# A change to a kernel

A Trainium2 kernel in raw Bass. Each change is traced through the code before it is run; then its result is given, and at the end why.

## The inputs

From the reference program:

~~~python
D_MODEL = 1024
BATCH = 1
SEQ = 256
DEPTH = 1
DEC_BATCH = 1
DEC_SEQ = 1024
PAST_LEN = 128
N_META = 16
RWKV_HEADS = 8
RWKV_HEAD_DIM = 64
RWKV_WIDTH = RWKV_HEADS * RWKV_HEAD_DIM
DIFF_HEADS = 4
DIFF_QK_DIM = 64
DIFF_V_DIM = 2 * DIFF_QK_DIM
DIFF_WIDTH = DIFF_HEADS * DIFF_V_DIM
MIX_WIDTH = RWKV_WIDTH + DIFF_WIDTH
DIFF_QK_WIDTH = DIFF_HEADS * 2 * DIFF_QK_DIM
IN_WIDTH = 3 * RWKV_WIDTH + 2 * DIFF_QK_WIDTH + DIFF_WIDTH
DECAY_LORA = 64
AAA_LORA = 64
GATE_LORA = 160
CONV_WIDTH = 3
ROPE_THETA = 500000.0
ROPE_DIMS = DIFF_QK_DIM // 4
D_FF = -(-8 * D_MODEL // (3 * 256)) * 256
Q_BLOCK = 128
NORM_EPS = 1e-6
GN_EPS = 64e-5
DECAY_SCALE = math.exp(-0.5)
kernel_name = "hymba_rwkv7_diffattn_encoder"
~~~

The reference program's inputs, by name, type and shape:

~~~text
x_prompt: float32 [1, 256, 1024]
x_sample: float32 [1, 1024, 1024]
meta_tokens: float32 [16, 1024]
ln1_g: float32 [1, 1024]
w_in: float32 [1, 1024, 3072]
conv_rkv: float32 [1, 3, 1536]
mix_w: float32 [1, 2, 1024]
mix_a: float32 [1, 2, 1024]
mix_g: float32 [1, 1024]
decay_w0: float32 [1, 2, 512]
decay_w1: float32 [1, 2, 1024, 64]
decay_w2: float32 [1, 2, 64, 512]
aaa_a0: float32 [1, 2, 512]
aaa_a1: float32 [1, 2, 1024, 64]
aaa_a2: float32 [1, 2, 64, 512]
gate_g1: float32 [1, 1024, 160]
gate_g2: float32 [1, 160, 512]
k_k: float32 [1, 512]
k_a: float32 [1, 512]
r_k: float32 [1, 8, 64]
lnx_g: float32 [1, 512]
lnx_b: float32 [1, 512]
q_norm_g: float32 [1, 64]
k_norm_g: float32 [1, 64]
diff_lambdas: float32 [1, 4, 64]
subln_g: float32 [1, 128]
w_out: float32 [1, 1024, 1024]
ln2_g: float32 [1, 1024]
w_gate: float32 [1, 1024, 2816]
w_up: float32 [1, 1024, 2816]
w_down: float32 [1, 2816, 1024]
~~~

## The kernel

This version passes the check below. Parts that the changes do not touch are left out, as marked.

~~~python
import math
from contextlib import ExitStack
import numpy as np
import concourse.bass as bass
from concourse import mybir
from concourse.alu_op_type import AluOpType as ALU
F32 = mybir.dt.float32
F32R = mybir.dt.float32r
ACT = mybir.ActivationFunctionType
AX_X = mybir.AxisListType.X
ds = bass.ds
P = 128
D = 1024
META = 16
LEN_A, LEN_B = META + 256, META + 1024
TOK = LEN_A + LEN_B
# ... lines 17 to 19 left out
OUT_TILES = 10
# ... lines 21 to 29 left out
FT = RW // P
HEADS = 4
# ... lines 32 to 37 left out
BLK = 32
# ... lines 39 to 41 left out
EACH = 2 * FT
# ... lines 43 to 72 left out
        lo = BLK * (n // 2) + 2 * (n % 2)
# ... lines 74 to 77 left out
        before = s[:, None] < t[None, :] if d == 0 else s[:, None] > t[None, :]
# ... lines 79 to 113 left out
class Ctx(ExitStack):
# ... lines 115 to 117 left out
    def sb(self, name, shape, dtype=F32):
        return self.enter_context(self.nc.sbuf_tensor(f"{self.stage}_{name}", list(shape), dtype))
# ... lines 120 to 122 left out
        return self.enter_context(self.nc.sbuf_tensor(f"{self.stage}_{name}", list(shape), dtype, side="right"))
    def sem(self, name):
        self.sems.append(self.nc.alloc_semaphore(name=f"{self.stage}_{name}"))
        return self.sems[-1]
# ... lines 127 to 133 left out
    def place(self, sem):
        return [i for i, own in enumerate(self.sems) if own is sem][0]
class Chain:
    def __init__(self, eng, sem, base=0):
        self.eng, self.sem, self.base, self.n = eng, sem, base, 0
# ... lines 139 to 148 left out
        last = nc.tensor.matmul(out[:, w * head.shape[1]:(w + 1) * head.shape[1]], squares[:, w * P:(w + 1) * P], head,
                                start=True, stop=True)
# ... lines 151 to 154 left out
        last = nc.tensor.matmul(out[:, w * P:w * P + tn], values[:, w * P:(w + 1) * P], ident[:, 0:tn],
                                start=True, stop=True)
# ... lines 157 to 165 left out
def norm_project_prep(nc, g):
# ... lines 167 to 185 left out
    UNITS_OF = [(f, s) for f in range(FT) for s in range(len(SEGS))]
    NU = len(UNITS_OF)
# ... lines 188 to 197 left out
    with Ctx(nc, "pj") as c:
# ... lines 199 to 217 left out
        q, rows, kk, kds, bon = (late.sb(n, (P, 512)) for n in ("q", "rows", "kk", "kds", "bon"))
        sg, av, cs, ex, kd = (slots(n) for n in ("sg", "av", "cs", "ex", "kd"))
        tot, st = late.sb("tot", (P, 2, 512 // CH)), late.sb("st", (P, 2, 2 * 512 // P))
# ... lines 221 to 276 left out
        with nc.Block() as block:
# ... lines 278 to 405 left out
            def _(pe):
# ... lines 407 to 459 left out
                def decays(u, d):
# ... lines 461 to 470 left out
                    for ps, rows, sem in ((psw, HALVES[0], w_prod), (psa, HALVES[1], a_prod)):
# ... lines 472 to 520 left out
            def _(act):
# ... lines 522 to 530 left out
                def high_part(t):
                    act.wait_ge(taken, 2 * t + 2)
                    nc.scalar.copy(g.nh[:, :, t * P:(t + 1) * P], nt[t % 2]).then_inc(high, 1)
                def cut_weights(p):
# ... lines 535 to 537 left out
                    nc.scalar.copy(line(w[p % 2][0]), line(packed[p % 2])).then_inc(cut_high, 1)
                def copy_out(i):
# ... lines 540 to 545 left out
                    nc.scalar.copy(raw[p % 2][:, CUTS[n]:CUTS[n + 1]], acc[bank_of(i)][:, 0:widths[n]]).then_inc(copied, 1)
# ... lines 547 to 563 left out
                def keep_low_rank(n):
                    act.wait_ge(used, KT * (n + 1))
                    nc.scalar.copy(partial[:, 0:widths[n]], quarter_ps[:, 0:widths[n]]).then_inc(partial_kept, 1)
                    keep_rows(hidg[:, 0, :], gate_ps, slice(0, P), ACT.Sigmoid, n).then_inc(gate_kept, 1)
# ... lines 568 to 571 left out
                def keep_fold(n):
                    act.wait_ge(folded, n + 1)
                    keep_rows(hidg[:, 1, :], quarter_ps, slice(0, BLK), ACT.Sigmoid, n).then_inc(fold_kept, 1)
# ... lines 575 to 582 left out
                def root_k(u):
                    act.wait_ge(floored, u + 1)
                    nc.scalar.activation(st[:, 0, 0:width(u) // HD], st[:, 0, 0:width(u) // HD], ACT.Sqrt).then_inc(k_rooted, 1)
                def to_rows(u):
# ... lines 587 to 589 left out
                    nc.scalar.copy(span(rows, u).rearrange("p (a b) -> p a b", b=HD), wide(st[:, 1, 0:width(u) // HD], 2, (P, width(u) // HD, HD))).then_inc(in_rows, 1)
# ... lines 591 to 682 left out
            def _(dve):
# ... lines 684 to 697 left out
                def remainder(t):
                    dve.wait_ge(high, t + 1)
                    at = slice(t * P, (t + 1) * P)
                    tt(g.nl[:, :, at], nt[t % 2], g.nh[:, :, at].bitcast(F32), ALU.subtract).then_inc(rest, 1)
                def rest_of_weights(p):
                    dve.wait_ge(cut_high, p + 1)
                    tt(line(w[p % 2][1]), line(packed[p % 2]), line(w[p % 2][0]).bitcast(F32), ALU.subtract).then_inc(cut_rest, 1)
# ... lines 705 to 730 left out
                def mixes(item):
                    n, kt = ITEMS[item]
                    dve.wait_ge(neared, item + 1)
                    for i, (name, d) in enumerate(KINDS):
# ... lines 735 to 738 left out
                def convolve(p):
# ... lines 740 to 746 left out
                    for lo, ln, _p in SEQS:
                        nc.vector.scalar_tensor_tensor(
                            out=mixed[s][:, lo + 1:lo + ln], in0=raw[s][:, lo:lo + ln - 1], scalar=tap(0),
                            in1=mixed[s][:, lo + 1:lo + ln], op0=ALU.mult, op1=ALU.add).then_inc(chain, 1)
                    dve.wait_ge(chain, 3 * p + 3)
                    for lo, ln, _p in SEQS:
                        last = nc.vector.scalar_tensor_tensor(
                            out=mixed[s][:, lo:lo + ln - 1], in0=raw[s][:, lo + 1:lo + ln], scalar=tap(2),
                            in1=mixed[s][:, lo:lo + ln - 1], op0=ALU.mult, op1=ALU.add)
                    last.then_inc(conved, 1)
                def floor(u):
# ... lines 758 to 760 left out
                    nc.vector.tensor_scalar(st[:, 0, 0:width(u) // HD], psq[:, 0:width(u) // HD], 1e-24, None, ALU.max).then_inc(floored, 1)
                def invert_k(u):
# ... lines 763 to 765 left out
                    nc.vector.reciprocal(st[:, 1, 0:width(u) // HD], st[:, 0, 0:width(u) // HD]).then_inc(k_inverted, 1)
# ... lines 767 to 769 left out
                def to_come(u):
                    c3 = chunked(cs[1], u)
                    dve.wait_ge(scanned, 2 * u + 2)
                    tt(chunked(ex[1], u), c3[:, :, CH - 1:CH].to_broadcast([P, count(u), CH]), c3, ALU.subtract).then_inc(mirrored, 1)
# ... lines 774 to 807 left out
                def unit(u):
# ... lines 809 to 827 left out
                    if u + 1 < NU:
                        floor(u + 1)
                    operands(u, 0)
                    if u + 1 < NU:
# ... lines 832 to 880 left out
                        invert_k(0)
                    if i in w1_at:
                        unit(w1_at[i])
                bonus_of(NU - 1)
def chunk_at(d, n):
    return n if d == 0 else CHUNKS - 1 - n
HALVES = (slice(0, CH), slice(CH, P))
QUADS = tuple(slice(BLK * q, BLK * (q + 1)) for q in range(P // BLK))
PTOK8 = TOK // (2 * len(QUADS))
BANK_CUTS = sorted({PTOK8 * n for n in range(2 * len(QUADS) + 1)} | set(range(0, TOK, 512)))
def steps_of(grp):
# ... lines 892 to 898 stand in the diff
    chained = Chain(pool, chain)
    nc.gpsimd.memset(inv[:, :, :, :], 0.0).then_inc(chain, 1)
    chained.n += 1
    pool.wait_ge(chain, chained.n)
    chained(nc.gpsimd.memset(inv[:, :, :, :].rearrange("p a i j -> p a (i j)")[:, :, ::BLK + 1], 1.0))
    for lo in range(0, NG, PAIR):
        grp = slice(lo, lo + PAIR)
        for j in range(BLK - 1):
            rows, cols = BLK - 1 - j, j + 1
            shape = [P, PAIR, rows, cols]
            part = tmp[:, :, 0:rows * cols].rearrange("p a (i m) -> p a i m", m=cols)
            under = inv[:, grp, j + 1:BLK, 0:cols]
            chained(nc.gpsimd.tensor_tensor(part, at[:, grp, j, j + 1:BLK].unsqueeze(3).to_broadcast(shape),
                                            inv[:, grp, j, 0:cols].unsqueeze(2).to_broadcast(shape), ALU.mult))
            chained(nc.gpsimd.tensor_tensor(under, under, part, ALU.add))
LOADED = (slice(1, 5), slice(3, 7))
R_AT, I_AT = (1, 6), (0, 7)
def chunk_ops(eng, g, to, d, x, n):
    us, lo = slice(x * FT, (x + 1) * FT), chunk_at(d, n) * 4 * CH
    rows = g.sx[d, :, HALVES[x], :].rearrange("f p w -> p f w")
    return eng.dma_start(to[HALVES[d], us, LOADED[d], :].rearrange("p u x t -> p u (x t)"), rows[:, :, lo:lo + 4 * CH])
def chunk_v(eng, g, to, d, n):
    at = chunk_at(d, n) * FT * CH
    return eng.dma_start(to[HALVES[1 - d], d, :, :].rearrange("p (x f) t -> p x (f t)", x=2),
                         g.vt_dram[:, at:at + FT * CH].rearrange("(x t) w -> t x w", x=2))
def scaled_identity(nc, g, to, d, n):
    rows = HALVES[d]
# ... lines 926 to 928 left out
    b, lo, hi, _q = OUT_ORDER[w]
    return eng.dma_start(to, g.w_out[lo * P:hi * P, b * 512:(b + 1) * 512].rearrange("(k p) n -> p k n", p=P))
OUT_ORDER = [(b, ks, ks + 2, q) for q, (b, lo) in enumerate(((0, KT // 2), (1, KT // 2), (0, 0), (1, 0))) for ks in (lo, lo + 2)]
WEIGHTS_AHEAD = 4
def chunks_and_mix(nc, g):
    LAST, FIRSTS = CHUNKS - 1, CHUNKS // 2
    TILES, PAIRS = FIRSTS, EACH // 2
    READY = TILES - 2
    GROUPS = ((3, ((512, 896, -5 * META),)),
              (6, ((PAD_B + META, 512, -5 * META), (896, 1088, -5 * META))),
              (11, ((META, LEN_A, -META), (1088, PAD_B + LEN_B, -5 * META))))
# ... lines 940 to 943 left out
    g.z_stores = 16 * sum(len(runs) for _m, runs in GROUPS)
# ... lines 945 to 947 left out
    with Ctx(nc, "ch") as c:
# ... lines 949 to 971 left out
        st, scale = c.sb("st", (P, 2, TILES, EACH)), c.sb("scale", (P, TILES, EACH))
# ... lines 973 to 980 left out
        two_chunks = lambda m: slice(TILES - 1 - m, TILES + 1 + m, 2 * m + 1)
# ... lines 982 to 986 left out
        CHAN, TOKS = HALVES, HALVES[::-1]
        RAI = (slice(0, 3), slice(5, 8))
        KB = slice(3, 5)
# ... lines 990 to 994 left out
        with nc.Block() as block:
            @block.sync
            def _(sp):
# ... lines 998 to 1017 left out
                for n in range(CHUNKS):
# ... lines 1019 to 1027 left out
                    if n in BONUS_AT:
# ... lines 1029 to 1033 left out
                        sp.dma_start(g.bon[HALVES[i % 2], k, :], g.bonus[row:row + CH, :]).then_inc(bonus_in, 16)
# ... lines 1035 to 1042 left out
                for sem in g.heads_stored:
                    sp.wait_ge(sem, 16 * (HEADS // 2))
# ... lines 1045 to 1058 left out
            def _(pe):
                mm = nc.tensor.matmul
# ... lines 1061 to 1201 left out
            def _(act):
                copy = nc.scalar.copy
                def keep_bst(d, n):
# ... lines 1205 to 1207 left out
                    copy(flat(bst[d][n % 2][:, :, :]), from_state[d][:, :]).then_inc(bst_copied[d], 1)
                def keep_u(d, n):
# ... lines 1210 to 1212 left out
                    copy(flat(vs[n % 3][CHAN[d], d, :, :]), to_state[d][CHAN[d], :]).then_inc(u_copied[d], 1)
# ... lines 1214 to 1247 left out
                def root(b):
                    lo, hi = BATCHES[b]
                    act.wait_ge(floored, b + 1)
                    nc.scalar.activation(st[:, 1, lo:hi, :], st[:, 0, lo:hi, :], ACT.Sqrt).then_inc(rooted, 1)
# ... lines 1252 to 1269 left out
            def _(dve):
# ... lines 1271 to 1305 left out
                for n in range(CHUNKS):
# ... lines 1307 to 1314 left out
                    if n == FIRSTS:
                        for sem in g.heads_stored:
                            dve.wait_ge(sem, 16 * (HEADS // 2))
# ... lines 1318 to 1327 left out
                def invert(b):
                    lo, hi = BATCHES[b]
                    dve.wait_ge(rooted, b + 1)
                    nc.vector.reciprocal(scale[:, lo:hi, :], st[:, 1, lo:hi, :]).then_inc(inverted, 1)
# ... lines 1332 to 1378 left out
def solve_and_attention_in(nc, g):
    TILES, BANKS, SLOTS = 2 * HEADS, 3, 3
    PAIRS_N = CHUNKS // 2
    with Ctx(nc, "sa") as c:
# ... lines 1383 to 1387 left out
        st = [c.sb(f"st{s}", (P, PTOK8)) for s in range(2)]
        rows = [c.sb(f"rows{s}", (P, PTOK8)) for s in range(2)]
# ... lines 1390 to 1411 left out
        heads_in = [c.sem(f"heads_in{h}") for h in range(HEADS)]
# ... lines 1413 to 1428 left out
        with nc.Block() as block:
            @block.sync
            def _(sp):
# ... lines 1432 to 1461 left out
                def load_heads(h):
                    row = (5 * FT + h) * P
                    sp.dma_start(head_rows[h][:, 0:TOK], g.proj[row:row + P, :]).then_inc(heads_in[h], 16)
# ... lines 1465 to 1506 left out
                g.solve_stored = [(sem, n) for sems, n in ((c.lend(below_stored), 32 * (NG // 2)), (c.lend(v_stored), 16 * (len(RANGES) // 2)))
# ... lines 1508 to 1514 left out
            def _(pe):
# ... lines 1516 to 1536 left out
                def part(n):
# ... lines 1538 to 1542 left out
                    for u in range(2 * FT):
                        for d in range(2):
                            left, right = (ab[m % SLOTS][d][HALVES[x], u // FT, u % FT, i, :] for i in range(2))
                            last = nc.tensor.matmul(bank[HALVES[d], u * CH:(u + 1) * CH], left, right, start=True, stop=True)
                    last.then_inc(products, 1)
                def turn_heads(h):
# ... lines 1549 to 1553 left out
                    for w, (t0, tn) in enumerate(VTILES):
                        last = nc.tensor.transpose(head_bank(h)[0:tn, w * P:(w + 1) * P], head_rows[h][:, t0:t0 + tn], ident[:, :])
                    last.then_inc(heads_turned, 1)
                def turn_v(r):
# ... lines 1558 to 1562 left out
                    for q in range((hi - lo) * FT):
                        at, f = q // FT * CH, q % FT
                        for h in HALVES:
# ... lines 1566 to 1571 left out
                for t in range(TILES - 1):
# ... lines 1573 to 1577 left out
                    if t == 0:
# ... lines 1579 to 1581 left out
                        part(0)
                    part(3 * t + 1)
                    part(3 * t + 2)
                    part(3 * t + 3)
# ... lines 1586 to 1591 left out
                for h in range(1, HEADS):
                    turn_heads(h)
            @block.scalar
            def _(act):
                def square(t):
# ... lines 1597 to 1602 left out
                    nc.scalar.activation(sq[t % 2][:, 0:TOK], raw[t % 2][:, :], ACT.Square).then_inc(squared, 1)
                def root(t):
# ... lines 1605 to 1607 left out
                    nc.scalar.activation(rows[t % 2][:, :], st[t % 2][:, :], ACT.Sqrt).then_inc(rooted, 1)
                def keep(n):
# ... lines 1610 to 1615 left out
                    to = slice(n % GS * 2 * FT, (n % GS + 1) * 2 * FT)
                    for q, quad in enumerate(QUADS):
                        lo = q % 2 * BLK
                        nc.scalar.copy(diag[grp % 2][quad, to, :], got[quad, :, lo:lo + BLK])
                    for q in (1, 3):
                        last = nc.scalar.copy(below[grp % 2][QUADS[q], to, :], got[QUADS[q], :, 0:BLK])
                    last.then_inc(kept, 1)
                def keep_v(r):
# ... lines 1624 to 1628 left out
                    nc.scalar.copy(vt[r % 2][:, 0:n, :].rearrange("p a b -> p (a b)"), banks[:, 0:n * CH]).then_inc(v_copied, 1)
# ... lines 1630 to 1645 left out
                for h in ACT_HEADS:
                    keep_heads(nc.scalar.copy, act, h).then_inc(heads_by_act, 1)
            @block.vector
            def _(dve):
                def inverse(t):
# ... lines 1651 to 1653 left out
                    nc.vector.tensor_scalar(st[t % 2][:, :], psq[:, 0:PTOK8], 1e-6, None, ALU.add).then_inc(meaned, 1)
                    dve.wait_ge(meaned, t + 1)
                    nc.vector.reciprocal(st[t % 2][:, :], st[t % 2][:, :]).then_inc(inverted, 1)
                def with_sin(t):
                    dve.wait_ge(swp_in[t % 2], 64 * (t // 2 + 1))
                    nc.vector.scalar_tensor_tensor(out=rot[t % 2][:, :], in0=swp[t % 2][:, :], scalar=cut(swapped, t // HEADS, 1),
# ... lines 1660 to 1668 left out
                def scaled(t):
                    dve.wait_ge(added, t + 1)
                    dve.wait_ge(spreads, t + 1)
                    out, scale = (g.qr[:, t, :], HD ** -0.5) if t < HEADS else (g.kr[:, t - HEADS, :], 1.0)
                    nc.vector.scalar_tensor_tensor(out=out, in0=rot[t % 2][:, :], scalar=scale, in1=psn[:, 0:TOK],
# ... lines 1674 to 1695 left out
                    keep_heads(nc.vector.tensor_copy, dve, h).then_inc(heads_copied, 1)
def attention(nc, g):
    units = []
    v0 = 0
    for a, ln, _p in SEQS:
        pieces = -(-ln // P)
        units += [(a + t, a, ln, v0) for t in range(META, ln, P)]
        v0 += pieces
    NU = len(units)
    assert NU == OUT_TILES
    units = [(h,) + u for h in range(HEADS) for u in units]
# ... lines 1707 to 1712 stand in the diff
        lam = g.lam
        lams = c.sb("lams", (P, 4))
        solve_chain, first_in = c.sem("solve_chain"), c.sem("first_in")
        FIRST_TURN = ALL - 4 * EARLY
        pS = [c.ps(f"pS{x}", (P, 3 * 512)) for x in range(2)]
        pT, pO = c.ps("pT"), c.ps("pO")
        ident_in, chain, lamb = c.sem("ident_in"), c.sem("chain"), c.sem("lamb")
# ... lines 1720 to 1725 stand in the diff
        bat0 = [sum(batches[:k]) for k in range(ALL + 1)]
        row_sum = lambda k, x: st[k % 2][:, 1, 1:2] if x else g.z0[:, units[k][0], k % NU:k % NU + 1]
        pTail = pO[:, P:2 * P]
        with nc.Block() as block:
            @block.sync
            def _(sp):
                sp.dma_start(ident[:, :], g.small_of("ident")).then_inc(ident_in, 16)
                for sem, n in g.solve_stored:
                    sp.wait_ge(sem, n)
                for q in (1, 3):
                    sp.dma_start(g.below_first[QUADS[q], :, :].rearrange("p u c -> p (u c)"), g.below[q // 2, :, 0]).then_inc(first_in, 16)
                sp.wait_ge(first_in, 32)
            @block.gpsimd
            def _(pool):
                substitute(nc, pool, g.at, g.inv, g.solve_tmp, solve_chain)
            @block.tensor
            def _(pe):
                mm = nc.tensor.matmul
                def score(k):
                    h, q0, a, ln, v0 = units[k]
# ... lines 1746 to 1758 stand in the diff
                        pe.wait_ge(diffed, k + 1)
                        pe.wait_ge(act_copied, bat0[k])
                    if b == 1:
                        pe.wait_ge(act_copied, bat0[k] + 1)
                    for w in tiles_of[k][b]:
                        kn = min(P, ln - w * P)
                        to = pTail[0:kn, :] if b == 2 else pT[0:kn, w % 4 * P:(w % 4 + 1) * P]
                        last = nc.tensor.transpose(to, pr[k % 2][0][:, w * P:w * P + kn], ident[:, :])
                    last.then_inc(turned, 1)
                def times_v(k):
                    h, q0, a, ln, v0 = units[k]
# ... lines 1770 to 1772 left out
                    tiles = -(-ln // P)
                    for w in range(tiles):
                        kn = min(P, ln - w * P)
                        last = mm(pO[:, 0:P], amT[k % 2][0:kn, w, :], g.vt[0:kn, h, v0 + w, :], start=(w == 0), stop=(w == tiles - 1))
# ... lines 1777 to 1779 left out
                for k in range(1, ALL + 2):
                    if k < ALL:
                        score(k)
                    if k <= ALL:
# ... lines 1784 to 1786 left out
                    if k <= ALL:
# ... lines 1788 to 1790 left out
            def _(act):
                def exp(k, x):
                    ln = units[k][3]
                    act.wait_ge(maxed[x], k + 1)
                    nc.scalar.activation(pr[k % 2][x][:, 0:ln], pS[x][:, 0:ln], ACT.Exp,
                                         bias=st[k % 2][:, x, 0:1], accum_out=row_sum(k, x)).then_inc(exped[x], 1)
                def turn_copy(k, b):
                    act.wait_ge(turned, bat0[k] + b + 1)
                    if b == 0 and k >= 2:
                        act.wait_ge(outs, k - 1)
                    ln, tiles = units[k][3], tiles_of[k][b]
                    full = min(tiles.stop, ln // P)
                    if full > tiles.start:
                        n = full - tiles.start
                        last = nc.scalar.copy(amT[k % 2][:, tiles.start:full, :], pT[:, 0:n * P].rearrange("p (w t) -> p w t", w=n))
                    if full < tiles.stop:
# ... lines 1807 to 1815 stand in the diff
                    if 1 <= k <= ALL:
                        turn_copy(k - 1, 0)
                    if k < ALL:
                        exp(k, 0)
                        exp(k, 1)
                    if 1 <= k <= ALL:
                        for b in range(1, batches[k - 1]):
# ... lines 1823 to 1828 stand in the diff
                chained = Chain(dve, chain)
                def lambda_sums():
                    for x in range(2):
                        nc.vector.tensor_tensor(lam[:, 2 * x * HD:(2 * x + 1) * HD], lam[:, 2 * x * HD:(2 * x + 1) * HD],
                                                lam[:, (2 * x + 1) * HD:(2 * x + 2) * HD], ALU.mult).then_inc(chain, 1)
                    chained.n += 2
                    dve.wait_ge(chain, chained.n)
                    nc.vector.reduce_sum(lams[:, 0:2], lam[:, :].rearrange("p (x n) -> p x n", x=2)[:, :, 0:HD], AX_X).then_inc(lamb, 1)
                def lambdas():
                    dve.wait_ge(lamb, 2)
                    chained(nc.vector.tensor_tensor(lams[:, 2:3], lams[:, 1:2], lams[:, 0:1], ALU.subtract))
                    chained(nc.vector.tensor_scalar(lams[:, 3:4], lams[:, 2:3], -LAMBDA_INIT, None, ALU.add))
                def largest(k, x):
                    ln = units[k][3]
                    dve.wait_ge(scores[x], k + 1)
                    nc.vector.reduce_max(st[k % 2][:, x, 0:1], pS[x][:, 0:ln], AX_X, negate=True).then_inc(maxed[x], 1)
                def difference(k):
                    ln = units[k][3]
                    s = st[k % 2]
# ... lines 1848 to 1850 left out
                    chained(nc.vector.tensor_scalar(s[:, 1, 3:4], s[:, 1, 2:3], lams[:, 3:4], row_sum(k, 0),
                                                    ALU.mult, ALU.mult))
                    p0, p1 = pr[k % 2][0][:, 0:ln], pr[k % 2][1][:, 0:ln]
                    nc.vector.scalar_tensor_tensor(out=p0, in0=p1, scalar=s[:, 1, 3:4], in1=p0,
                                                   op0=ALU.mult, op1=ALU.add).then_inc(diffed, 1)
                def turn_inverse(j):
                    grp, part = j // 4, slice(j % 2 * BLK // 2, (j % 2 + 1) * BLK // 2)
                    if j == 0:
                        for sem, n in g.solve_stored:
                            dve.wait_ge(sem, n)
                    dve.wait_ge(solve_chain, links_until(grp // PAIR))
                    if j % 4 < 2:
                        nc.vector.transpose(g.by_col_early[:, grp, :, part].rearrange("p u c -> p c u"), g.inv[:, grp, part, :])
# ... lines 1864 to 1869 stand in the diff
                        difference(k - 1)
                    if k < ALL:
                        largest(k, 0)
# ... lines 1873 to 1878 stand in the diff
    NU = OUT_TILES
    with Ctx(nc, "as") as c:
        by_row_late, by_col_late = (c.sb(n, (P, NG - EARLY, UNITS, BLK)) for n in ("by_row", "by_col")) if EARLY < NG else (None, None)
        by_row_of = lambda grp, rows: g.by_row_early[rows, grp, :, :] if grp < EARLY else by_row_late[rows, grp - EARLY, :, :]
        by_col_of = lambda grp, rows: g.by_col_early[rows, grp, :, :] if grp < EARLY else by_col_late[rows, grp - EARLY, :, :]
        below = c.sb("below", (P, NG - 1, UNITS, BLK))
        below_of = lambda grp, rows, u: below[rows, grp - 1, u, :] if grp else g.below_first[rows, u, :]
        PU = UNITS // 2
        PIECES = len(range(0, CHUNKS, GS // 2))
        half = [c.sb(f"half{s}", (P, PU, BLK)) for s in range(2)]
        half_ps, whole_ps = ([c.ps(f"{n}{s}") for s in range(2)] for n in ("half_ps", "whole_ps"))
        turn_ps = c.ps("turn_ps", (P, 3 * 512))
        st = c.sb("st", (P, 3, HEADS, NU))
        ident, sg = c.sb("ident", (P, P)), c.sb("sg", (P, 1))
        room = g.y_last[:, :, :, :].rearrange("p m e t -> p (m e t)")
        piece_of = lambda n: room[:, n * NU * P:(n + 1) * NU * P]
        sq = [piece_of(h).rearrange("p (u t) -> p u t", t=P) for h in range(HEADS)]
# ... lines 1896 to 1904 left out
        two = lambda name: [nc.alloc_semaphore(name=f"first_{name}{d}") for d in range(2)]
# ... lines 1906 to 1909 left out
        c.sems += [sem for sem, _n in g.solve_stored]
        c.callback(c.reset)
        with nc.Block() as block:
            @block.sync
            def _(sp):
# ... lines 1915 to 1923 left out
                for d in range(2):
                    for x in range(2):
                        sp.dma_start(g.decay[HALVES[d], x * FT:(x + 1) * FT, :], g.etot[HALVES[x], d, :, :]).then_inc(chunk_consts, 16)
                def load_first_step():
                    sp.wait_ge(by_col_made, NG - EARLY)
                    sp.wait_ge(by_row_made, NG - EARLY)
# ... lines 1930 to 1934 left out
                for h in range(HEADS):
# ... lines 1936 to 1942 left out
            def _(pool):
                nc.gpsimd.memset(est[QUADS[1], :, :, 0:BLK], 0.0)
                nc.gpsimd.memset(est[QUADS[2], :, :, BLK:CH], 0.0).then_inc(zeroed, 1)
                for grp in range(NG):
                    if grp >= EARLY:
                        pool.wait_ge(by_col_made, grp - EARLY + 1)
                        pool.wait_ge(by_row_made, grp - EARLY + 1)
                    for q, rows in enumerate(QUADS):
# ... lines 1951 to 1957 left out
                for d in range(2):
                    nc.gpsimd.memset(g.vs_first[HALVES[d], d, :, :], 0.0)
                for d in range(2):
                    last = nc.gpsimd.memset(g.ops_first[HALVES[1 - d], :, R_AT[d], :], 0.0)
                last.then_inc(g.zeroed, 1)
            @block.vector
            def _(dve):
                nc.vector.tensor_scalar(sg[:, :], cut(g.par_sb, PCOLS["subln_g"], 1), 1.0 - LAMBDA_INIT, None, ALU.mult
                                        ).then_inc(gained, 1)
                def turn_inverse(grp):
                    nc.vector.transpose(by_col_late[:, grp - EARLY, :, :].rearrange("p u c -> p c u"), g.inv[:, grp, :, :]).then_inc(by_col_made, 1)
                    nc.vector.transpose(by_row_late[:, grp - EARLY, :, :].rearrange("p u c -> p c u"),
# ... lines 1970 to 1977 left out
                def sum_up(h):
                    dve.wait_ge(squared, h + 1)
                    nc.vector.reduce_sum(st[:, 0, h, :], sq[h], AX_X).then_inc(summed, 1)
                def invert():
                    nc.vector.scalar_tensor_tensor(out=st[:, 1, :, :], in0=g.z0[:, :, :], scalar=1e-6, in1=g.z0[:, :, :],
                                                   op0=ALU.mult, op1=ALU.mult).then_inc(summed, 1)
                    dve.wait_ge(summed, HEADS + 1)
                    nc.vector.scalar_tensor_tensor(out=st[:, 0, :, :], in0=st[:, 0, :, :], scalar=1 / P, in1=st[:, 1, :, :],
                                                   op0=ALU.mult, op1=ALU.add).then_inc(floored, 1)
                    dve.wait_ge(floored, 1)
                    nc.vector.reciprocal(st[:, 1, :, :], st[:, 0, :, :]).then_inc(inverted, 1)
                def scale(h):
                    dve.wait_ge(rooted, 1)
                    nc.vector.tensor_tensor(g.o_rows[:, h], g.o_rows[:, h], wide(st[:, 2, h, :], 2, (P, NU, P)), ALU.mult
                                            ).then_inc(scaled, 1)
                for h in range(HEADS):
# ... lines 1994 to 1997 left out
                for p in range(2, PIECES):
                    if p % 2 == 0 and p < 2 + 2 * HEADS:
                        scale(p // 2 - 1)
                    if p % 2 and EARLY + p // 2 - 1 < NG:
                        turn_inverse(EARLY + p // 2 - 1)
                    keep_whole(p)
            @block.tensor
            def _(pe):
                mm = nc.tensor.matmul
                def first_ready(p):
                    grp = p // 2
                    if p % 2 == 0:
                        if grp:
                            pe.wait_ge(below_in[grp], 32)
                        if grp >= EARLY:
                            pe.wait_ge(by_col_made, grp - EARLY + 1)
                    if p >= 2:
                        pe.wait_ge(half_copied, p - 1)
                def first(p, u):
                    grp, u0 = p // 2, p % 2 * PU
                    for h in range(2):
                        q = QUADS[2 * h + 1]
                        last = mm(half_ps[p % 2][QUADS[2 * h], u * BLK:(u + 1) * BLK], below_of(grp, q, u0 + u),
# ... lines 2021 to 2023 left out
                def second_ready(p):
                    grp = p // 2
                    if grp >= EARLY:
                        pe.wait_ge(by_row_made, grp - EARLY + 1)
# ... lines 2028 to 2030 left out
                def second(p, u):
                    grp, u0 = p // 2, p % 2 * PU
                    for d in range(2):
                        q = QUADS[2 * d]
                        one, two = by_row_of(grp, q)[:, u0 + u, :], half[p % 2][q, u, :]
                        left, right = (one, two) if d == 0 else (two, one)
                        last = mm(whole_ps[p % 2][QUADS[3 * d], u * BLK:(u + 1) * BLK], left, right, start=True, stop=True)
# ... lines 2038 to 2061 left out
            def _(act):
                def square(h):
                    nc.scalar.activation(sq[h], g.o_rows[:, h], ACT.Square).then_inc(squared, 1)
                def root():
                    act.wait_ge(inverted, 1)
                    nc.scalar.activation(st[:, 2, :, :], st[:, 1, :, :], ACT.Sqrt).then_inc(rooted, 1)
                def keep_head(h):
# ... lines 2069 to 2071 left out
                    nc.scalar.activation(oT[h % 2], turn_ps[:, 0:NU * P], ACT.Copy, scale=sg[:, 0:1]).then_inc(kept, 1)
# ... lines 2073 to 2089 left out
def out_project(nc, g):
    with Ctx(nc, "op") as c:
# ... lines 2092 to 2100 left out
        st = c.sb("st", (P, 4))
# ... lines 2102 to 2137 left out
        with nc.Block() as block:
# ... lines 2139 to 2180 left out
            def _(pe):
# ... lines 2182 to 2220 left out
                def up_half(q, n):
                    y, part = quarter_of(q)
# ... lines 2223 to 2242 left out
            def _(act):
                def cut_w(w):
                    act.wait_ge(w_loaded[w], 16)
                    nc.scalar.copy(w_high[weight_at(w)], piece(w)).then_inc(w_cut, 1)
                def cut_m0(ks, loaded_sem, sem):
                    act.wait_ge(loaded_sem, 16)
                    nc.scalar.copy(m_high[0][:, ks, :], m0[ks.start]).then_inc(sem, 1)
                def cut_m(i, s, t):
# ... lines 2251 to 2253 left out
                    nc.scalar.copy(m_high[s][:, :, :], m[s][:, :, :]).then_inc(m_cut, 1)
                def high(t):
                    act.wait_ge(taken, t + 1)
                    nc.scalar.copy(g.nh[:, :, ds(t * P, P)], n2[:, :, ds(t * P, P)]).then_inc(n_high, 1)
                def cut_t3(t):
                    act.wait_ge(summed, SUMS * (t - SPLIT) + 3)
                    at = (t - SPLIT) * P
                    nc.scalar.copy(g.t3[0][:, :, at:at + P], new_first).then_inc(t3_cut, 1)
                def tile(i, s, t):
# ... lines 2263 to 2265 left out
                    nc.scalar.activation(xn[:, :], x[s], ACT.Square, accum_out=st[:, 0:1]).then_inc(squared, 1)
                    root(i, s)
                def root(i, s):
                    act.wait_ge(chain[s], 2 * i + 1)
                    nc.scalar.activation(st[:, 2:3], st[:, 1:2], ACT.Sqrt).then_inc(rooted, 1)
# ... lines 2271 to 2288 left out
                def cut_left(q):
                    y, part = quarter_of(q)
# ... lines 2291 to 2298 left out
                    nc.scalar.copy(lefts[:, q % 4, 0, :], g.raw[:, y, part, :]).then_inc(left_high, 1)
                def keep(y):
# ... lines 2301 to 2306 left out
                    nc.scalar.copy(early_sum[:, y, :].rearrange("p (n t) -> p n t", n=2), acc[y][:, :, 0:CW]).then_inc(kept, 1)
                def square_last():
                    act.wait_ge(added, OUT_TILES)
                    act.wait_ge(taken, OUT_TILES - 1)
                    nc.scalar.activation(tp[:, :, :].rearrange("p b n -> p (b n)"), x[1], ACT.Square, accum_out=st[:, 0:1]).then_inc(squared, 1)
# ... lines 2312 to 2332 left out
            def _(dve):
# ... lines 2334 to 2350 left out
                def rest_left(q):
                    y, part = quarter_of(q)
# ... lines 2353 to 2365 left out
                def scale(i, s, t):
# ... lines 2367 to 2370 left out
                    nc.vector.tensor_scalar(xn[:, :], x[s], st[:, 3:4], None, ALU.mult).then_inc(scaled, 1)
                def tile(i, s, t, half, ahead=True):
# ... lines 2373 to 2381 left out
                    if t is OUT_TILES - 1:
                        dve.wait_ge(raw_in[0], 32)
                        nc.vector.tensor_tensor(g.raw[:, 0, 2, :], g.raw[:, 0, 0, :], g.raw[:, 0, 2, :], ALU.subtract).then_inc(left_added, 1)
# ... lines 2385 to 2396 left out
                def token_sums_of(t):
# ... lines 2398 to 2403 left out
                    nc.vector.tensor_tensor(first, new_first, first, ALU.subtract).then_inc(summed, 1)
                    nc.vector.tensor_tensor(t4[:, :, at], second, new_second, ALU.subtract).then_inc(summed, 1)
                    ready(1)
                    nc.vector.tensor_tensor(new_first, new_second, new_first, ALU.subtract).then_inc(summed, 1)
# ... lines 2408 to 2413 left out
                    nc.vector.tensor_tensor(g.t3[1][:, :, at], new_first, g.t3[0][:, :, at].bitcast(F32), ALU.subtract).then_inc(summed, 1)
# ... lines 2415 to 2428 left out
def ffn(nc, g):
# ... lines 2430 to 2437 left out
    PAIR = {(0, P1): 0, (0, P2): 0, (1, P1): 1, (1, P2): 1, (0, P7): 2, (0, P4): 2, (0, P5): 3, (0, P3): 3, (0, P6): 0,
# ... lines 2439 to 2447 left out
    with Ctx(nc, "ff") as c:
# ... lines 2449 to 2473 left out
        rows = [tiles_in(flat_n2[:, s * 2560:(s + 1) * 2560]) for s in range(2)]
# ... lines 2475 to 2517 left out
        with nc.Block() as block:
# ... lines 2519 to 2687 left out
            def _(act):
                def cut_left(q):
# ... lines 2690 to 2696 left out
                    nc.scalar.copy(lefts[:, q % LEFTS, 0, :], raw[:, y, QUARTER[p], :]).then_inc(high, 1)
                def cut_right(to, whole_t):
                    nc.scalar.copy(to[0][:, :, :], whole_t).then_inc(t_high, 1)
                def keep(j, y, p):
# ... lines 2701 to 2716 left out
                    nc.scalar.copy(in_two(to), got(y, p)).then_inc(kept, 1)
# ... lines 2718 to 2735 left out
                def cut_down(i):
# ... lines 2737 to 2740 left out
                    nc.scalar.copy(left_high[s], left_raw[s]).then_inc(left_cut, 1)
# ... lines 2742 to 2751 left out
                    nc.scalar.copy(right_high[s], x[DOWN_SOURCE[p]][:, k, :]).then_inc(right_cut, 1)
                def keep_down(p):
# ... lines 2754 to 2757 left out
                    for t in range(SPLIT):
                        act.wait_ge(downed, SPLIT * p + t + 1)
                        nc.scalar.copy(to[t], bank(p, t)).then_inc(down_kept, 1)
# ... lines 2761 to 2782 left out
            def _(dve):
                tt = nc.vector.tensor_tensor
                def add_left(q):
                    j, y, p = UP[q]
                    part = lambda n: raw[:, y, n, :]
                    m = 2 * j + y
                    if p == P7:
                        dve.wait_ge(raw_in[y], 32 * (j + 1))
                        tt(part(2), part(0), part(2), ALU.subtract).then_inc(added, 1)
                    if p == P5:
                        dve.wait_ge(low, pos[j, y, P7] + 1)
                        tt(part(2), part(3), part(2), ALU.subtract).then_inc(added, 1)
                        dve.wait_ge(added, 4 * m + 2)
                        tt(part(0), part(0), part(2), ALU.add).then_inc(added, 1)
                    if p == P3:
                        dve.wait_ge(added, 4 * m + 3)
                        tt(part(1), part(1), part(2), ALU.subtract).then_inc(added, 1)
                def rest_left(q):
                    j, y, p = UP[q]
                    dve.wait_ge(high, q + 1)
                    tt(lefts[:, q % LEFTS, 1, :], raw[:, y, QUARTER[p], :], lefts[:, q % LEFTS, 0, :].bitcast(F32), ALU.subtract).then_inc(low, 1)
                def rest_right(to, whole_t, turn):
                    dve.wait_ge(t_high, turn)
                    tt(to[1][:, :, :], whole_t, to[0][:, :, :].bitcast(F32), ALU.subtract).then_inc(t_low, 1)
# ... lines 2807 to 2836 left out
                def combine(j):
# ... lines 2838 to 2841 left out
                    tt(s_of[S3], gate["11"], gate["12"], ALU.subtract).then_inc(combined, 1)
                    tt(s_of[S1], gate["12"], gate["22"], ALU.add).then_inc(combined, 1)
                    dve.wait_ge(combined, 4 * j + 2)
                    tt(s_of[S2], s_of[S1], gate["11"], ALU.subtract).then_inc(combined, 1)
                    dve.wait_ge(combined, 4 * j + 3)
                    tt(s_of[S4], gate["21"], s_of[S2], ALU.subtract).then_inc(combined, 1)
                def add_right(i):
                    p, k = DOWN[i]
                    row = lambda n: x[n][:, k, :]
                    if p == D6:
# ... lines 2852 to 2854 left out
                        tt(row(2), row(3), row(2), ALU.subtract).then_inc(x_made, 1)
                        dve.wait_ge(x_made, 2 * k + 1)
                        tt(row(0), row(2), row(0), ALU.add).then_inc(x_made, 1)
                    if p == D4:
                        dve.wait_ge(right_rest, D2 * HF + k + 1)
                        tt(row(1), row(1), row(0), ALU.subtract).then_inc(x_made, 1)
                    if p == D5:
                        dve.wait_ge(right_rest, D6 * HF + k + 1)
                        dve.wait_ge(x_made, 2 * HF + k + 1)
                        tt(row(0), row(3), row(0), ALU.subtract).then_inc(x_made, 1)
                def rest_down(i):
# ... lines 2866 to 2868 left out
                    tt(left_low[s], left_raw[s], left_high[s].bitcast(F32), ALU.subtract).then_inc(left_rest, 1)
                    dve.wait_ge(right_cut, i + 1)
                    tt(right_low[s], x[DOWN_SOURCE[p]][:, k, :], right_high[s].bitcast(F32), ALU.subtract).then_inc(right_rest, 1)
# ... lines 2872 to 2905 left out
                tt(t2_whole, b22_whole, t1_whole, ALU.subtract).then_inc(t2_made, 1)
# ... lines 2907 to 2972 left out
        lo, wd = SCOLS[name]
# ... lines 2974 to 3004 left out
                        g.qr, g.kr = kept.sb("qr", (P, HEADS, TOK)), kept.sb("kr", (P, HEADS, TOK))
# ... lines 3006 to 3044 left out
    rows = [column(a["ln1_g"][0]), column(a["ln2_g"][0])]
# ... lines 3046 to 3083 left out
~~~

## The check

Each version is built for the chip and then run in the instruction-level simulator with its race detector on. The run must end, and the outputs must be finite and agree with the reference within bounds. A version can fail by a data race, a semaphore race, a deadlock, NaN or inf, wrong values, a read of memory that it has not written, or a refusal by the build. The simulator fills memory that was never written with NaN and refuses most reads of bytes that still belong to an earlier tile.

## Change 1, to the kernel above

~~~diff
--- before.py
+++ after.py
@@ -892,7 +892,7 @@
     return range(grp * GS, min((grp + 1) * GS, CHUNKS))
 def unit_of(n, x, f):
     return (n % GS // 2 * 4 + x * 2 + n % 2) * FT + f
-PAIR, EARLY = 2, 4
+PAIR, EARLY = 2, 3
 def links_until(pair):
     return 2 + (pair + 1) * 2 * (BLK - 1)
 def substitute(nc, pool, at, inv, tmp, chain):
@@ -1707,6 +1707,8 @@
     ALL = len(units)
     with Ctx(nc, "at") as c:
         ident = c.sb("ident", (P, P))
+        kh, kl = (c.sb(n, (P, TOK), F32R) for n in ("kh", "kl"))
+        qh, ql = ([c.sb(f"{n}{s}", (P, P), F32R) for s in range(2)] for n in ("qh", "ql"))
         pr = [[c.sb(f"pr{s}{x}", (P, LEN_B)) for x in range(2)] for s in range(2)]
         amT = [c.sb(f"amT{s}", (P, 9, P)) for s in range(2)]
         st = [c.sb(f"st{s}", (P, 2, 4)) for s in range(2)]
@@ -1720,6 +1722,12 @@
         two = lambda name: [c.sem(f"{name}0"), c.sem(f"{name}1")]
         scores, maxed, exped = two("scores"), two("maxed"), two("exped")
         diffed, outs, ocopied = c.sem("diffed"), c.sem("outs"), c.sem("ocopied")
+        k_high, k_low, q_high, q_low = (c.sem(n) for n in ("k_high", "k_low", "q_high", "q_low"))
+        KEYS = (slice(0, LEN_A), slice(LEN_A, TOK))
+        SHORT = sum(u[3] == LEN_A for u in units[:NU])
+        def splits_behind(k):
+            h, i = k // NU, k % NU
+            return [(h + 1, 0)] if i == NU // 2 and h + 1 < HEADS else [(h, 1)] if i == 0 and h else []
         turned, act_copied = c.sem("turned"), c.sem("act_copied")
         tiles_of = [[range(0, 4), range(4, 8), range(8, 9)] if u[3] == LEN_B else [range(0, 3)] for u in units]
         batches = [len(x) for x in tiles_of]
@@ -1746,13 +1754,16 @@
                     if k:
                         for x in range(2):
                             pe.wait_ge(exped[x], k)
+                    pe.wait_ge(q_low, k + 1)
+                    if k % NU in (0, SHORT):
+                        pe.wait_ge(k_low, 2 * h + (1 if k % NU == 0 else 2))
                     for lo in range(0, ln, 512):
                         hi = min(lo + 512, ln)
-                        for x, rows in enumerate(HALVES):
-                            last = mm(pS[x][:, lo:hi], g.qr[rows, h, q0:q0 + P], g.kr[rows, h, a + lo:a + hi],
-                                      start=True, stop=True)
-                            if hi == ln:
-                                last.then_inc(scores[x], 1)
+                        for n, (left, right) in enumerate(((ql, kh), (qh, kl), (qh, kh))):
+                            for x, rows in enumerate(HALVES):
+                                last = mm(pS[x][:, lo:hi], left[k % 2][rows, :], right[rows, a + lo:a + hi], start=n == 0, stop=n == 2)
+                                if hi == ln and n == 2:
+                                    last.then_inc(scores[x], 1)
                 def turn(k, b):
                     ln = units[k][3]
                     if b == 0:
@@ -1807,9 +1818,24 @@
                         kn = ln - full * P
                         last = nc.scalar.copy(amT[k % 2][0:kn, full, :], pTail[0:kn, :] if b == 2 else pT[0:kn, full * P:(full + 1) * P])
                     last.then_inc(act_copied, 1)
+                def high_keys(h, part):
+                    if h:
+                        for x in range(2):
+                            act.wait_ge(scores[x], NU * (h - 1) + SHORT if part == 0 else NU * h)
+                    nc.scalar.copy(kh[:, KEYS[part]], g.kr[:, h, KEYS[part]]).then_inc(k_high, 1)
+                def high_queries(k):
+                    if k >= 2:
+                        for x in range(2):
+                            act.wait_ge(scores[x], k - 1)
+                    q0 = units[k][1]
+                    nc.scalar.copy(qh[k % 2][:, :], g.qr[:, units[k][0], q0:q0 + P]).then_inc(q_high, 1)
                 def out_of(k):
                     act.wait_ge(outs, k + 1)
                     nc.scalar.copy(g.o_rows[:, units[k][0], k % NU, :], pO[:, 0:P]).then_inc(ocopied, 1)
+                high_queries(0)
+                high_keys(0, 0)
+                high_queries(1)
+                high_keys(0, 1)
                 act.wait_ge(lamb, 1)
                 nc.scalar.activation(lams[:, 0:2], lams[:, 0:2], ACT.Exp).then_inc(lamb, 1)
                 for k in range(ALL + 2):
@@ -1823,6 +1849,11 @@
                             turn_copy(k - 1, b)
                     if k >= 2:
                         out_of(k - 2)
+                    if k < ALL:
+                        for h, part in splits_behind(k):
+                            high_keys(h, part)
+                    if k + 2 < ALL:
+                        high_queries(k + 2)
             @block.vector
             def _(dve):
                 LINKS = 2 * NU
@@ -1864,6 +1895,17 @@
                     else:
                         nc.vector.transpose(g.by_row_early[:, grp, :, part].rearrange("p u c -> p c u"),
                                             g.inv[:, grp, :, part].rearrange("p i j -> p j i"))
+                def low_keys(h, part):
+                    dve.wait_ge(k_high, 2 * h + part + 1)
+                    nc.vector.tensor_tensor(kl[:, KEYS[part]], g.kr[:, h, KEYS[part]], kh[:, KEYS[part]].bitcast(F32), ALU.subtract).then_inc(k_low, 1)
+                def low_queries(k):
+                    q0 = units[k][1]
+                    dve.wait_ge(q_high, k + 1)
+                    nc.vector.tensor_tensor(ql[k % 2][:, :], g.qr[:, units[k][0], q0:q0 + P], qh[k % 2][:, :].bitcast(F32), ALU.subtract).then_inc(q_low, 1)
+                low_queries(0)
+                low_keys(0, 0)
+                low_queries(1)
+                low_keys(0, 1)
                 lambda_sums()
                 for k in range(ALL + 1):
                     if k:
@@ -1873,6 +1915,11 @@
                         largest(k, 1)
                     if k == 0:
                         lambdas()
+                    if k < ALL:
+                        for h, part in splits_behind(k):
+                            low_keys(h, part)
+                    if k + 2 < ALL:
+                        low_queries(k + 2)
                     if FIRST_TURN <= k < ALL:
                         turn_inverse(k - FIRST_TURN)
 def attention_out_and_solve_out(nc, g):
~~~

### Trace

1. Hunks in order.
 - `PAIR, EARLY = 2, 3`: resizes `by_row_early`/`by_col_early`, moves `FIRST_TURN`, and changes the late turns in the next stage.
 - New SBUF: `kh`, `kl` (P, 1312) and `qh`, `ql` (two slots of P×P), all F32R.
 - Four new semaphores, `KEYS`, `SHORT`, `splits_behind`.
 - PE `score`: three matmuls per chunk per half instead of one, with waits on `q_low` and `k_low`.
 - ACT: `high_keys`, `high_queries`, four prologue calls and calls at the end of each loop trip.
 - DVE: `low_keys`, `low_queries`, with the same pattern.

2. Constants. LEN_A = 272, LEN_B = 1040, TOK = 1312. `range(META, ln, P)` gives 2 short units and 8 long ones, so NU = 10, SHORT = 2, ALL = 40. KEYS are 0:272 and 272:1312. Short units use `a` = 0. Long ones use the second sequence start, which the TOK total puts at 272. The SEQS line itself is left out. Every `a + lo:a + hi` then stays in one part.

3. Does each `k_low` threshold match its producer? The key splits come in the order (0,0), (0,1), (1,0) at k=5, (1,1) at k=10, (2,0) at k=15, (2,1) at k=20, (3,0) at k=25, (3,1) at k=30. At k=35, `h + 1 < HEADS` is false. `low_keys(h, part)` waits for `k_high` 2h+part+1, the matching ordinal, and raises `k_low` to the same number. `score(10)` waits for 3, which is (1,0). `score(12)` waits for 4, which is (1,1). `score(32)` waits for 8, the last. Units between inherit the wait through PE program order.

4. Does `high_keys` overwrite `kh` while PE still reads it? (1,0) waits for both `scores` >= 2, so units 0 and 1 are done, the only head-0 readers of columns 0:272. (1,1) waits for 10, covering units 2 to 9. (3,1) waits for 30. The increment sits on the matmul with `n == 2` and `hi == ln`, last for that x; the Trainium skill's TensorE page states that matmuls complete in program order. The two x values have their own semaphores and both are waited on. The old DVE reader of `kh` is ordered too: `low_keys` raised `k_low`, PE waited for it, then raised `scores`. DVE's write of `kl` follows `k_high`, raised after those waits. No gap here.

5. The query slots. `high_queries(k)` for k >= 2 waits for both `scores` >= k-1, so unit k-2, the last user of slot k%2, is done. Trip 0 prepares unit 2 with `scores` >= 1; trip 37 prepares unit 39 with `scores` >= 38; `k + 2 < ALL` stops the rest. `low_queries(k)` waits for `q_high` k+1. `score(k)` waits for `q_low` k+1. DVE's earlier read of `qh` precedes `q_low`, hence also `scores`. All increments on each new semaphore come from one in-order queue.

6. Can these waits lock? Prologue: ACT does q0, k(0,0), q1, k(0,1), needing nothing from others at `h = 0`, k < 2. DVE follows in the same order, then reaches `lambda_sums`. ACT waits for `lamb` only after its four copies. PE's `score(0)` needs `q_low` 1 and `k_low` 1. That closes.

 Middle trip k=12. DVE does `difference(11)` and both `largest(12)`, then waits for `q_high` 15. ACT must finish `turn_copy(11, 0)`, the exps of 12 and `out_of(10)`. Those need PE transposes of 11, needing `diffed` 12 already issued by DVE, and `times_v(10)`, whose inputs ACT copied in trip 11. PE's `score(12)` needs `q_low` 13 from DVE trip 10 and `k_low` 4, also trip 10. PE needs nothing that DVE issues after the `q_high` wait. The exact placement of `times_v` is in lines left out, but `out_of(k - 2)` already stood in the ACT loop ahead of trip k+1.

 Trip 10: `high_keys(1, 1)` wants `scores` >= 10, while `exp(10, x)` has already needed `maxed` 11 and so 11 scores. No cycle.

 Trip 38 and later: no query call. Drain is unchanged.

7. Accumulation in PSUM. For chunk lo, the order is n=0 x0, n=0 x1, n=1 x0, and so on. x0 goes to `pS[0]`, x1 to `pS[1]`, separate tensors of three banks each. Within one bank a single group runs start, middle, stop before the next chunk moves on; chunks 0:512, 512:1024, 1024:1040 are one bank each. Could the two row tiles collide? The page forbids different row tiles in one bank; these never share one. `score(k)` still waits for `exped[x]` >= k, so readers of `pS` are finished.

8. Operand legality. `left[k % 2][rows, :]` and `right[rows, ...]` are both F32R, on the same partitions 0:64 or 64:128, with M = 128 and N = 512, 272 or 16. Their producers write F32R outputs. The DVE subtracts read `g.kr` and `kh` bitcast to F32, both from partition 0, so no quadrant mismatch. ACT and DVE may write SBUF freely. The pattern matches `g.nh`/`g.nl`.

9. Values. ql·kh + qh·kl + qh·kh omits only ql·kl, a product of two remainders. The query scale is already in `g.qr`. Column `q0` comes from `units[k][1]` and the head from `units[k][0]`, the same as in the old matmul. `g.kr` uses head h, also for the split made ahead. `g.qr` and `g.kr` come from the earlier block, as for the old PE reads.

10. EARLY = 3. FIRST_TURN = 40 - 12 = 28; j runs 0 to 11, groups 0, 1, 2, four pieces each, ending at k = 39. Group 2 waits for links_until(1) = 126, which `substitute` reaches. `j == 0` still waits for `solve_stored`. Are the late turns complete? CHUNKS = 22 by the group bounds, and 32-row DVE blocks over GS·2·FT units give GS = 4 and NG = 6. PIECES = 11. Late turns at p = 3, 5, 7 are groups 3, 4, 5; p = 9 gives 6, refused by `< NG`. That makes three increments of each made semaphore, equal to NG - EARLY in `load_first_step`.
 PE's group 3 starts at p = 6 and needs count 1, issued by DVE before `keep_whole(3)`. Group 4 at p = 8 needs the turn at DVE p = 5. Group 5 at p = 10 needs the turn at p = 7. `by_row_of`, `by_col_of` and the pool waits use EARLY consistently. Lines 1994 to 1997 are left out, but the printed loop covers every late group.

11. Space. The additions are 2 × 5248 + 4 × 512 = 12544 B. The early tensors give back 2 × 32 × 32 × 4 = 8192 B. Net growth in `at` is 4352 B per partition. In the next stage the late pair grows by the same 8192 B that the early pair lost. The total in `at` cannot be formed, since allocations are left out; this is the remaining build risk. The semaphore total cannot be formed either; four are added.

12. Weighing. No unordered access, wrong count or cycle appears. The riskiest new access is ACT overwriting `kh[:, KEYS[1]]` for the next head while long units of the old head might still stream it; `act.wait_ge(scores[x], ... NU * h)` closes it. The unseen space total is the main doubt. The forecast is that the version will pass.

Verdict before the run: it passes the check (chance of passing: 82 in 100).

### Result

The version failed with a data race.

~~~text
RaceCondition: Single-core race (core 0)
WRITE(at_lams) without proper synchronization with prior op READ(sa_vt1) that updates sa_v_stored1 to 32, but this WRITE only waited on sa_v_stored1 >= 16 since its last clear or decrement (16 increments before that are not counted). The prior op is SDMA packets on HWDGE queue of SP (qSPDynamicHW) engines 0,1,2,3,4,5,6,7,8,9,10,11,12,13,14,15 (#289 on engine 0).
Prior Instruction I-5439 :  SP DMACopy wait:S[sa_v_copied]>=4 out=[dt.float32@dram_vt_set+2816:[[5632, 128], [1, 1536]]] in=[dt.float32@sa_vt1_set:[[1536, 128], [1, 1536]]] queue=qSPDynamicHW mode=Copy oob_is_err=True cce_op=AluOpType.bypass single_packet=False ant_dge_precooked=True  update:S[sa_v_stored1]+=16
Current Instruction I-9275 : DVE TensorReduce wait:S[at_chain]>=2 out=[dt.float32@at_lams_set:[[4, 128], [1, 2]]] in=[dt.float32@heads_lam_set:[[256, 128], [128, 2], [1, 64]]] op=AluOpType.add axis=AxisListType.X  update:S[at_lamb]++1
~~~

## Trying a fix

The message names DVE's `reduce_sum` into `lams` (I-9275) as a write over bytes of `sa_vt1`. SP's store I-5439 reads that tile and takes `sa_v_stored1` to 32. The write's order reaches only count 16, so the second store may still be reading. The previous stage hands such stores on through `g.solve_stored`. DVE waits for them only in `turn_inverse` at `j == 0`, now at k = 28, long after `lambda_sums`; SP's own wait orders nothing on DVE. The likely trigger is the `kh`, `kl`, `qh`, `ql` allocations placed ahead of `lams`, which move it by 12544 B. DVE must hold the full counts before its first `lams` write. Waiting there also covers its later writes to `st` and `pr`, and through `lamb`, `maxed` and `turned` ACT's writes to `lams`, `pr`, `st` and `amT`.

~~~diff
--- before.py
+++ after.py
@@ -1887,7 +1887,4 @@
                 def turn_inverse(j):
                     grp, part = j // 4, slice(j % 2 * BLK // 2, (j % 2 + 1) * BLK // 2)
-                    if j == 0:
-                        for sem, n in g.solve_stored:
-                            dve.wait_ge(sem, n)
                     dve.wait_ge(solve_chain, links_until(grp // PAIR))
                     if j % 4 < 2:
@@ -1907,4 +1904,6 @@
                 low_queries(1)
                 low_keys(0, 1)
+                for sem, n in g.solve_stored:
+                    dve.wait_ge(sem, n)
                 lambda_sums()
                 for k in range(ALL + 1):
~~~

The moved wait asks for the same counts that SP already awaits, from stores issued in the previous stage, so it cannot form a cycle. Program order keeps it ahead of every `turn_inverse`. The four split pairs run before it: DVE had already passed them in the failing run without a report, which suggests that their tiles are clear. The main risk is another moved tile, or a fault in later stages that this stop hid. Chance of passing: 80 in 100.

The patched version passed the check.

The run confirms that DVE's early wait clears the reported race and deadlocks nothing; it was not run on a chip. The wait cures the fault. It gives up the overlap of `lambda_sums` and the first units with stores still in flight. The four split calls ahead of the loop on ACT and their four DVE counterparts still write `qh`, `kh`, `ql` and `kl` before any such wait. No printed line orders them after the stores, so they seem to rest on placement; the same wait could stand ahead of them on each of the two engines.

## Why change 1 failed

The rule, from the message and from `c.lend(v_stored)`: a compute engine's write over bytes that a store of the previous stage reads must be ordered after that read, here through the full count that the store raises. In the passing kernel the same write had no such wait, and only its address protected it.

A chip could be harmed (not run): the Trainium skill's DMA page says that only the full count shows completion, so lambda sums could be stored into `g.vt_dram` as values.

The trace in hindsight. Step 11 went wrong. It counted 12544 bytes only as a question of fit and never asked whose bytes the shifted tensors would now cover. Step 12 then said "No unordered access appears" in substance, having weighed only the new tensors and their semaphores. Its choice of the ACT overwrite of `kh` as the riskiest access was wrong too: that access is ordered, and the fault was an old write at a new address.

Step 10 held the clue: "`j == 0` still waits for `solve_stored`". It did not ask why that wait exists or which writes come before it. With EARLY = 3 the wait comes at k = 28, where it was k = 24, while `lambda_sums` runs before the loop. The order of the `c.sb` calls shows `pr`, `amT`, `st` and `lams` all moving up by 12544 bytes relative to `ident`; by printed sizes `lams` goes from 26432 to 38976 bytes past the start of `ident`. That was enough to see unguarded writes at new addresses; that `lams` reaches `sa_vt1` comes from the message. The 8192 bytes that the early pair gives back may move the stage's tensors as well; the lines that place that pair are left out.

The thresholds of steps 3 to 5, the late turns of step 10 and the 4352-byte net growth of step 11 hold.

To carry over. When a change adds, drops or resizes SBUF tensors in or before a stage that follows one with lent DMA semaphores, list the new tensors and every tensor that they move. Check that the compute engines' writes to each are ordered after the lent counts, by a wait on the writing engine or through another engine's semaphore, or cannot cover the bytes still being stored.
